# A change to a kernel

A Trainium2 kernel in raw Bass. Each change is traced through the code before it is run; then its result is given, and at the end why.

## The inputs

From the reference program:

~~~python
D_MODEL = 1024
BATCH = 1
SEQ = 512
DEPTH = 2
DEC_BATCH = 8
DEC_SEQ = 4
PAST_LEN = 1024
PAGE_SIZE = 128
N_A_LAYERS = DEPTH // 2
N_B_LAYERS = DEPTH - N_A_LAYERS
CHUNK = 128
A_WIDTH = 3 * D_MODEL // 4
A_GROUPS = 4
A_GROUP_DIM = A_WIDTH // A_GROUPS
MEM_TOKENS = 256
MEM_HEADS = 4
MEM_HEAD_DIM = 64
MEM_WIDTH = MEM_HEADS * MEM_HEAD_DIM
HEAD_DIM = 64
NSA_HEADS = A_WIDTH // HEAD_DIM
NSA_KV_HEADS = 4
GQA_GROUP = NSA_HEADS // NSA_KV_HEADS
NSA_WIDTH = NSA_HEADS * HEAD_DIM
KV_WIDTH = NSA_KV_HEADS * HEAD_DIM
N_BRANCH = 3
CMP_BLOCK = 32
CMP_STRIDE = 16
CMP_RATIO = CMP_BLOCK // CMP_STRIDE
CMP_HIDDEN = 2 * HEAD_DIM
SEL_BLOCK = 64
SEL_TOPK = 16
WINDOW = 512
SEL_Q_BLOCK = 32
ROPE_THETA = 500000.0
ROPE_DIM = HEAD_DIM // 4
D_FF = 4 * D_MODEL
DEEPNORM_ALPHA = (2.0 * DEPTH) ** 0.25
DEEPNORM_BETA = (8.0 * DEPTH) ** -0.25
LN_EPS = 1e-5
NEG = -1e30
FORCE_BONUS = 1e4
kernel_name = "yoco_gmlp_nsa_memory_decoder_step"
~~~

The reference program's inputs, by name, type and shape:

~~~text
x_prompt: float32 [1, 512, 1024]
x_sample: float32 [8, 4, 1024]
cache_cmp_kv: float32 [80, 128, 2, 4, 64]
cache_slc_kv: float32 [80, 128, 2, 4, 64]
cache_win_kv: float32 [8, 512, 2, 4, 64]
cache_mem_kv: float32 [2, 8, 256, 2, 4, 64]
page_table: int32 [8, 8]
mem_prompt: float32 [1, 256, 1024]
w_in_a: float32 [1, 1024, 1792]
ln_v_g: float32 [1, 768]
ln_v_b: float32 [1, 768]
w_spatial: float32 [1, 4, 128, 128]
b_spatial: float32 [1, 4, 128]
w_out_a: float32 [1, 1024, 1024]
w_in_b: float32 [1, 1024, 1060]
w_out_b: float32 [1, 1024, 1024]
w_kv_shared: float32 [1024, 1536]
cmp_pe: float32 [32, 2, 64]
w_phi1: float32 [32, 2, 64, 128]
w_phi2: float32 [2, 128, 64]
w_mem_kv: float32 [2, 1024, 512]
ln1_g: float32 [2, 1024]
ln1_b: float32 [2, 1024]
ln2_g: float32 [2, 1024]
ln2_b: float32 [2, 1024]
w_up: float32 [2, 1024, 4096]
w_down: float32 [2, 4096, 1024]
~~~

## The kernel

This version passes the check below. Parts that the changes do not touch are left out, as marked.

~~~python
from contextlib import ExitStack
import numpy as np
import concourse.bass as bass
from concourse import mybir
F32 = mybir.dt.float32
F32R = mybir.dt.float32r
I32 = mybir.dt.int32
ACT = mybir.ActivationFunctionType
ALU = mybir.AluOpType
AX = mybir.AxisListType.X
P = 128
D = 1024
KD = D // P
SEQ, NB, DEC = 512, 8, 4
SAMP = NB * DEC
TOK = SEQ + SAMP
HALF = TOK // 2
NQT = SEQ // P
NT = NQT + 1
AW = 768
# ... lines 21 to 100 left out
W_MEM, W_INA, W_OUTA, W_MLP0, W_KV, W_INB, W_OUTB, W_MLP1 = 0, 4, 11, 15, 47, 53, 58, 62
N_SLOTS = 94
T_MEM, T_INA, T_OUTA, T_MLP0 = 0, 8, 22, 30
T_KV = T_MLP0 + 2 * (16 + 8)
T_INB = T_KV + 30
T_OUTB = T_INB + 25
T_MLP1 = T_OUTB + 8
def build(nc, w, o, scratch):
    with ExitStack() as ctx:
# ... lines 110 to 120 left out
        ps = ctx.enter_context(nc.psum_tensor("ps", [P, 8, 512], F32))
# ... lines 122 to 193 left out
        tile_done = sem("tile_done")
# ... lines 195 to 219 left out
        def out_of(t):
            n = sum(x == dve_reads[t] for x in dve_reads[:t + 1])
            return (read_dve if dve_reads[t] else read_act), n
# ... lines 223 to 231 left out
        def split_hi(act, par, loaded_at, tiles_at, n):
            act.wait_ge(raw_in[par], loaded_at)
            if tiles_at is not None:
                act.wait_ge(tile_done, tiles_at)
            nc.scalar.activation(w_hi[:, par, 0:n], w_raw[:, par, 0:n], ACT.Copy).then_inc(hi_ready, 1)
# ... lines 237 to 253 left out
        def feature_tile(pe, par, bank, c0, nk, width, src_hi, src_lo, late=None):
# ... lines 255 to 266 left out
            mm.then_inc(tile_done, 1)
# ... lines 268 to 273 left out
        def pe_feature_slots(pe, s0, n_slots, t0):
            for s in range(s0, s0 + n_slots):
                pe.wait_ge(split_ready, s + 1)
                for n in range(2):
                    t = t0 + 2 * (s - s0) + n
                    if t >= 2:
                        pe.wait_ge(*out_of(t - 2))
                    feature_tile(pe, s % 2, 2 * (t % 2), P * n, KD, 256, xk(x_hi), xk(x_lo))
        def pe_token_slot(pe, s, t0, n_tok_tiles, a_hi, a_lo, width):
# ... lines 283 to 285 left out
            for j in range(n_tok_tiles):
                t = t0 + j
                if t >= 2:
                    pe.wait_ge(*out_of(t - 2))
# ... lines 290 to 379 left out
        def half_tile(pe, par, bank, c0, nk, width, src_hi, src_lo, half, midway=None):
            wv_hi = w_hi[:, par, 0:nk * width].rearrange("p (k c) -> p k c", c=width)
            wv_lo = w_lo[:, par, 0:nk * width].rearrange("p (k c) -> p k c", c=width)
            for k in range(nk):
# ... lines 384 to 387 left out
                for x, (lhsT, rhs) in enumerate(terms):
                    mm = nc.tensor.matmul(ps[:, bank, 0:HALF], lhsT, rhs, start=k == 0 and x == 0,
                                          stop=k == nk - 1 and x == 2)
            return mm
        def pe_tail(pe, j):
            tiles, per = tail_tiles(j), TAIL[j] // 2
            last = [W_OUTA + 2, W_MLP0 + 30, W_OUTB + 2, W_MLP1 + 30][j]
            if per == 2:
                nk, width, src_hi, src_lo = KD, 256, xk(x_hi), xk(x_lo)
            else:
                nk, width, src_hi, src_lo = 16, P, lambda k: h_hi[:, k, :], lambda k: h_lo[:, k, :]
            for i, (t, m) in enumerate(tiles):
                if i % per == 0:
                    pe.wait_ge(split_ready, last + i // per + 1)
                if i < 2:
                    pe.wait_ge(*out_of(t - 2))
                half_tile(pe, (last + i // per) % 2, tail_bank(j, i, 0), P * (i % per), nk, width, src_hi, src_lo,
                          0).then_inc(tail_done, 1)
            for i, (t, m) in enumerate(tiles):
# ... lines 407 to 411 left out
                half_tile(pe, (last + i // per) % 2, tail_bank(j, i, 1), P * (i % per), nk, width, src_hi, src_lo, 1,
                          midway).then_inc(tile_done, 1)
        def tail_square(act, j, i, half):
            t, m = tail_tiles(j)[i]
            ready = out_of(t) if half else (tail_read, tail_base(j) + i + 1)
            step = KD - TAIL[j] + half * TAIL[j] + i
            act_square(act, resid[:, m, cols_of(half)], step % 2, *ready, j + 1, step, cols_of(half))
        def tail_sums(pool, j, i, half):
            t, m = tail_tiles(j)[i]
            ready = out_of(t) if half else (tail_read, tail_base(j) + i + 1)
            step = KD - TAIL[j] + half * TAIL[j] + i
            pool_sums(pool, resid[:, m, cols_of(half)], step % 2, *ready, j + 1, step, cols_of(half))
        def tail_add(dve, j, i, half):
            t, m = tail_tiles(j)[i]
            r, out = resid[:, m, cols_of(half)], ps[:, tail_bank(j, i, half), 0:HALF]
            if half:
                dve.wait_ge(tile_done, t + 1)
# ... lines 429 to 442 left out
        def act_tail(act, j):
# ... lines 444 to 450 left out
            if nxt is not None:
# ... lines 452 to 457 left out
            if nxt is not None:
                act_split(act, nxt + 1)
            if j == 1:
                act_kv(act, 0)
                act_kv(act, 1)
# ... lines 463 to 488 left out
        def dve_norm(dve, j, half, between=None):
            cols = cols_of(half)
            for m in range(KD + 2):
                if m == 4 and between is not None:
# ... lines 493 to 505 left out
        def dve_tail(dve, j):
# ... lines 507 to 513 left out
            if nxt is not None:
# ... lines 515 to 519 left out
            if nxt is not None:
# ... lines 521 to 527 left out
        MLP_W, MLP_T = (W_MLP0, W_MLP1), (T_MLP0, T_MLP1)
# ... lines 529 to 535 left out
        def pe_mlp(pe, l):
            for h in range(2):
                s0, t0 = MLP_W[l] + 16 * h, MLP_T[l] + 24 * h
                up_read, down_read = out_of(t0)[1], out_of(t0 + 16)[1]
                def up(i, first, last):
# ... lines 541 to 543 left out
                    for e in range(2):
                        pe.wait_ge(split_ready, s0 + e + 1 + 2 * i)
                        for n in range(2):
                            pe.wait_ge(read_act, up_read + 2 * e + n - 2 + 4 * i)
                            feature_tile(pe, (s0 + e) % 2, 2 * ((t0 + n) % 2), P * n, KD, 256, xk(x_hi), xk(x_lo))
                def down(i, first, last):
# ... lines 550 to 552 left out
                    for e in range(2):
                        pe.wait_ge(split_ready, s0 + 8 + e + 1 + 2 * i)
                        pe.wait_ge(read_dve, down_read + e - 2 + 2 * i)
                        if first and e == 1:
                            pe.wait_ge(*out_of(t0 + 15))
                        feature_tile(pe, (s0 + e) % 2, 2 * ((t0 + e) % 2), 0, 16, P,
                                     lambda k: h_hi[:, k, :], lambda k: h_lo[:, k, :],
                                     (13, 32 * l + 16 * h + 16) if first and e == 0 else None)
                def first_slots():
                    def normed(half, midway=None):
                        par = s0 % 2
                        wv_hi, wv_lo = (x[:, par, :].rearrange("p (k c) -> p k c", c=256) for x in (w_hi, w_lo))
                        for k in range(KD):
                            if midway is not None and k == 4:
                                midway()
                            pe.wait_ge(ln_lo, half_no(2 * l, half) + k + 1)
                            for n in range(2):
# ... lines 570 to 572 left out
                                for x, (lhsT, rhs) in enumerate(terms):
                                    mm = nc.tensor.matmul(ps[:, 2 * ((t0 + n) % 2) + half, 0:HALF], lhsT, rhs,
                                                          start=k == 0 and x == 0, stop=k == KD - 1 and x == 2)
                                if half == 1 and k == KD - 1:
                                    mm.then_inc(tile_done, 1)
# ... lines 578 to 580 left out
                    for n in range(2):
                        half_tile(pe, (s0 + 1) % 2, 4 + 2 * ((t0 + n) % 2), P * n, KD, 256, xk(x_hi), xk(x_lo), 0)
                    normed(1)
                    for n in range(2):
                        half_tile(pe, (s0 + 1) % 2, 5 + 2 * ((t0 + n) % 2), P * n, KD, 256, xk(x_hi), xk(x_lo),
                                  1).then_inc(tile_done, 1)
                pe.wait_ge(*out_of(t0 - 1))
                each(pe, 4, up, False, h == 0)
                pe.wait_ge(*out_of(t0 + 14))
                pe.wait_ge(h_lo_ready, 32 * l + 16 * h + 13)
                each(pe, 4, down, h == 1, True)
        def act_mlp(act, l):
            for h in range(2):
                s0, t0, q0 = MLP_W[l] + 16 * h, MLP_T[l] + 24 * h, 32 * l + 16 * h
# ... lines 595 to 597 left out
                def up(i, first, last):
                    for e in range(2):
                        if not (first and e == 0):
                            split(i, e, 0, t0 + 2 * e + 4 * i)
                        for n in range(2):
                            t, q = t0 + 2 * e + n, q0 + 2 * e + n
                            act.wait_ge(tile_done, t + 1 + 4 * i)
                            act.wait_ge(sq_h_ready, max(q - 1, 0) + 4 * i)
                            bank = 2 * (t % 2) + (4 if first and e == 1 else 0)
                            nc.scalar.activation(halves(tmp[:, n, :]), ps[:, bank:bank + 2, 0:HALF],
                                                 ACT.Relu).then_inc(read_act, 1)
                            act.wait_ge(read_act, out_of(t)[1] + 4 * i)
                            nc.scalar.activation(h_hi[:, bass.ds(4 * i + 2 * e + n, 1), :], tmp[:, n:n + 1, :],
                                                 ACT.Square).then_inc(h_hi_ready, 1)
                def down(i, first, last):
                    for e in range(2):
                        if not (last and e == 1):
                            split(i, e, 8, t0 + 16 + e + 2 * i)
                        if last:
                            continue
                        if h == 1:
                            t = t0 + 16 + e
                            act_square(act, resid[:, bass.ds(2 * i + e, 1), :], e, read_dve, out_of(t)[1] + 2 * i,
# ... lines 621 to 623 left out
        def dve_mlp(dve, l):
            for h in range(2):
                s0, t0, q0 = MLP_W[l] + 16 * h, MLP_T[l] + 24 * h, 32 * l + 16 * h
# ... lines 627 to 637 left out
                def down(i, first, last):
                    for e in range(2):
# ... lines 640 to 643 left out
                        t = t0 + 16 + e
                        dve.wait_ge(tile_done, t + 1 + 2 * i)
# ... lines 646 to 654 left out
        def pool_mlp(pool, l):
            pool_clear_sums(pool, 2 * l + 2)
            for h in range(2):
                t0, q0 = MLP_T[l] + 24 * h, 32 * l + 16 * h
                def up(i, first, last):
                    for e in range(2):
                        for n in range(2):
                            t, q = t0 + 2 * e + n, q0 + 2 * e + n
                            pool.wait_ge(read_act, out_of(t)[1] + 4 * i)
# ... lines 664 to 666 left out
                def down(i, first, last):
                    if last:
                        return
                    for e in range(2):
                        pool_sums(pool, resid[:, bass.ds(2 * i + e, 1), :].rearrange("p a t -> p (a t)"), e,
                                  read_dve, out_of(t0 + 16 + e)[1] + 2 * i, 2 * l + 2, 2 * i + e)
# ... lines 673 to 685 left out
                def down(i, first, last):
                    for e in range(2):
                        s = s0 + 8 + e
                        sp.wait_ge(split_ready, s - 1 + 2 * i)
                        dst = w_raw[:, s % 2, :].rearrange("p (k c) -> p k c", c=P)
                        rows = m_down[h * FF // 2:(h + 1) * FF // 2, bass.ds(P * e + 2 * P * i, P)]
                        sp.dma_start(dst, rows.rearrange("(k p) n -> p k n", p=P)).then_inc(raw_in[s % 2], 16)
                each(sp, 4, up, False)
                each(sp, 4, down, False)
        def sp_slots(sp, s0, n):
# ... lines 696 to 701 stand in the diff
        x_whole = sem("x_whole")
        rows_clear = sem("rows_clear")
        small_in = sem("small_in")
        pages_in = sem("pages_in")
        first_page_in = sem("first_page_in")
        more_consts_in = sem("more_consts_in")
        half_in = sem("half_in")
        phi1_in = sem("phi1_in")
        phi1_b_in = sem("phi1_b_in")
# ... lines 711 to 797 left out
        def pe_turn_group(pe, raw, n, n_str, first_wait):
            c, s = n // 8 % 2, n % 8
            at = raw[0:n_str, 0:STRIDE * ROW].rearrange("p (s e x) -> p s e x", s=8, e=2)
# ... lines 801 to 818 left out
        def act_turn_hi(act, n0, n1):
            for n in range(n0, n1):
# ... lines 821 to 823 left out
                for src, hi, _ in turn_views(n):
                    ins = nc.scalar.activation(hi, src, ACT.Copy)
# ... lines 826 to 859 left out
        def compress_copy(eng, who, dst):
            for c in range(2):
                for s in range(8):
# ... lines 863 to 866 left out
                    for e in range(2):
                        for hp in range(2):
                            src = ps[HD * hp:HD * hp + HD, 2 + n % 4, 64 * e:64 * (e + 1)].rearrange("p (g n) -> p g n", g=2)
                            to = dst[HD * e:HD * e + HD, c, s, :].rearrange("p (g h n) -> p g h n", g=2, h=2)[:, :, hp, :]
                            ins = nc.scalar.activation(to, src, ACT.Copy) if who == "act" else nc.vector.tensor_copy(to, src)
# ... lines 872 to 951 left out
        def act_stage0(act):
            def phi(c):
                act.wait_ge(phi1_values_in if c else phi1_in, 32)
                nc.scalar.activation(phi_tiles(phi_hi)[:, :, c, :], phi_tiles(phi_raw)[:, :, c, :], ACT.Copy).then_inc(phi_hi_ready, 1)
# ... lines 956 to 971 left out
        def dve_stage0(dve):
            def phi(c):
                dve.wait_ge(phi_hi_ready, c + 1)
                lo, raw, hi = (phi_tiles(t)[:, :, c, :] for t in (phi_lo, phi_raw, phi_hi))
                nc.vector.tensor_tensor(lo, raw, hi.bitcast(F32), ALU.subtract).then_inc(phi_ready[c], 1)
# ... lines 977 to 1037 left out
        def pool_stage1(pool):
            pool.wait_ge(turned, 48)
            pool.dma_start(x_rows[:, 0:4, :], w["x_prompt"][0].rearrange("(j p) d -> p j d", p=P)).then_inc(rows_in, 16)
            pool.dma_start(x_rows[0:SAMP, 4, :], w["x_sample"].rearrange("b t d -> (b t) d")).then_inc(rows_in, 16)
# ... lines 1042 to 1064 left out
        def act_stage1(act):
            for n in range(10, 14):
                act.wait_ge(x_turned, n + 1)
                k = 4 * (n % 2)
                nc.scalar.activation(m_hi[:, k:k + 4, (n - 10) // 2 * P:((n - 10) // 2 + 1) * P],
                                     ps[:, 4 + n % 4, :].rearrange("p (k m) -> p k m", k=4), ACT.Copy).then_inc(mem_hi_ready, 1)
            for s in range(W_MEM, W_MEM + 4):
# ... lines 1072 to 1075 left out
                if s in (W_MEM + 1, W_MEM + 2):
                    k = s - W_MEM - 1
                    nc.scalar.activation(x3(x_hi)[:, 4 * k:4 * k + 4, :], resid[:, 4 * k:4 * k + 4, :],
                                         ACT.Copy).then_inc(x_hi_ready, 1)
                for j in range(2):
                    t = 2 * s + j
                    act.wait_ge(tile_done, t + 1)
                    nc.scalar.activation(mkv[:, s // 2, j, 256 * (s % 2):256 * (s % 2) + 256],
                                         ps[:, 2 * (t % 2), 0:256], ACT.Copy).then_inc(read_act, 1)
            meet(act, 1)
        def dve_stage1(dve):
            for n in range(14):
                dve.wait_ge(x_turned, n + 1)
                k = 4 * (n % 2)
                bank = ps[:, 4 + n % 4, :]
                if n < 10:
                    m, c = (P, P * (n // 2)) if n < 8 else (SAMP, SEQ)
                    nc.vector.tensor_copy(resid[:, k:k + 4, c:c + m],
                                          bank[:, 0:4 * m].rearrange("p (k m) -> p k m", k=4)).then_inc(x_read, 1)
# ... lines 1095 to 1132 left out
        def pe_att(pe, att, sm, before=no_prep):
# ... lines 1134 to 1174 left out
        def att_copy(eng, e, att, sm, v):
# ... lines 1176 to 1182 left out
            if e == 0:
                nc.scalar.activation(dst, src, ACT.Copy).then_inc(sm["pt_act"], 1)
            else:
                nc.vector.tensor_copy(dst, src).then_inc(sm["pt_dve"], 1)
        def act_att(act, att, sm, before):
            duos, outs, done = att["duos"], att["outs"], 0
            for k in range(len(duos) + VALUE_LAG + 1):
# ... lines 1190 to 1205 left out
                while done < len(outs) and outs[done]["duo"] < k - VALUE_LAG:
# ... lines 1207 to 1209 left out
                    nc.scalar.activation(x["hi"], src.rearrange("p (a t) -> p a t", a=x["hi"].shape[1]),
                                         ACT.Copy).then_inc(sm["hi"], 1)
# ... lines 1212 to 1269 left out
        def act_samples(act, k0):
            nc.scalar.activation(x3(x_hi)[:, k0:KD, SEQ:TOK], o_s[:, k0:KD, :], ACT.Copy).then_inc(samples_hi, 1)
# ... lines 1272 to 1335 left out
        def act_mem_key(act, M, sm, b):
# ... lines 1337 to 1339 left out
            nc.scalar.activation(M["kt"][:, b % 2, :, :], ps[:, M["key_bank"] + b % 2, :].rearrange("p (t m) -> p t m", t=2),
                                 ACT.Copy).then_inc(sm["kt_ready"], 1)
# ... lines 1342 to 1345 left out
        def act_mem_sums(act, M, sm):
            act.wait_ge(sm["summed"], M["past"]["summed"] + 1)
            nc.scalar.activation(M["sums"][:, 0:8 * P].rearrange("p (b c) -> p b c", b=2), ps[0:8, 0:2, :],
                                 ACT.Copy).then_inc(sm["exp_done"], 1)
# ... lines 1350 to 1415 left out
        def mem_att(qt, kt, rows):
            duos, outs = [], []
            for tt in range(2):
                for i in range(NQT):
                    def scores(bank, tt=tt, i=i):
                        for e in range(2):
                            half = slice(HD * e, HD * e + HD)
                            yield ps[:, bank + e, 0:MEM], qt[half, tt, i * P:(i + 1) * P], kt[half, tt, :], True, True
                    duos.append({"block": None, "prepared": 0, "scores": scores, "n": MEM, "gate": None, "nth": len(duos), "pos": i,
                                 "free_at": max(len(duos) - PT_PLACES + 1, 0), "out": tt, "first": i == 0, "opens": i == 0, "last": i == NQT - 1, "blocks": lambda bank: (),
# ... lines 1426 to 1435 left out
        def pool_stage2(pool):
# ... lines 1437 to 1442 left out
            pool.wait_ge(*out_of(7))
# ... lines 1444 to 1451 left out
            for m in range(KA):
                pool_sums(pool, v_t[:, m, :], m % 2, *out_of(T_INA + KA + m), 0, m)
# ... lines 1454 to 1462 left out
        def pe_stage2(pe):
# ... lines 1464 to 1470 left out
            for g in range(4):
                mm = nc.tensor.matmul(ps[0:SAMP, 6, 4 * g:4 * g + 4], cst[0:DEC, C_REP:C_REP + SAMP], wst[0:DEC, g, 0:DEC],
# ... lines 1473 to 1476 left out
            pe.wait_ge(*out_of(T_OUTA - 1))
            pe_mem_keys(pe, MA, mem_a)
            pe.wait_ge(v_normed, KA)
            for n in range(10):
                j, part = n // 2, n % 2
                m = P if j < 4 else SAMP
# ... lines 1483 to 1490 left out
            for n in range(KA):
                if n >= 2:
                    pe.wait_ge(mix_read, n - 1)
                for g, pp in group_parts(n):
                    cols = slice(n * P + pp.start, n * P + pp.stop)
                    for j in range(NQT):
                        nc.tensor.matmul(ps[pp, 2 * (n % 2), j * P:(j + 1) * P], v_rows[:, j, cols], wst[:, g, :],
                                         start=True, stop=True)
                    mm = nc.tensor.matmul(ps[pp, 2 * (n % 2) + 1, 0:SAMP], v_rows[0:SAMP, 4, cols], wbd[:, g, :],
# ... lines 1500 to 1520 left out
        def act_stage2(act):
            for s in range(W_INA, W_INA + 7):
                act_split(act, s + 1)
                for n in range(2):
                    t = T_INA + 2 * (s - W_INA) + n
                    x = t - T_INA
                    act.wait_ge(tile_done, t + 1)
                    dst = (u_t[:, x, :] if x < KA else v_t[:, x - KA, :] if x < 2 * KA else qm_a[:, x - 2 * KA, :])
                    nc.scalar.activation(halves(dst), pair(t), ACT.Gelu_apprx_tanh if x < 2 * KA else ACT.Copy).then_inc(read_act, 1)
                    if KA <= x < 2 * KA:
                        act_square(act, v_t[:, x - KA, :], x % 2, *out_of(t), 0, x - KA)
# ... lines 1532 to 1541 left out
            for n in range(KA):
                act.wait_ge(gated, n + 1)
                nc.scalar.activation(x_tile(x_hi, n), u_t[:, n, :], ACT.Copy).then_inc(gated_hi, 1)
# ... lines 1545 to 1548 left out
        def dve_stage2(dve):
# ... lines 1550 to 1556 left out
            for g in range(4):
                ins = nc.vector.tensor_tensor(wbd[:, g, :].rearrange("p (b t) -> p b t", b=NB),
                                              strided(ps[0:SAMP, 6, 4 * g:4 * g + 1], (0, NB), (1, DEC)),
                                              strided(cst[0:SAMP, C_BD:C_BD + 1], (1, NB), (0, DEC)), ALU.mult)
            ins.then_inc(wbd_ready, 1)
            dve.wait_ge(*out_of(T_OUTA - 1))
# ... lines 1563 to 1573 left out
            for n in range(10):
                j, part = n // 2, n % 2
                m = P if j < 4 else SAMP
                dve.wait_ge(vt_turned, n + 1)
                width = 512 if part == 0 else AW - 512
                nc.vector.tensor_copy(v_rows[0:m, j, 512 * part:512 * part + width],
                                      ps[0:m, 4 + n % 4, 0:width]).then_inc(vt_read, 1)
# ... lines 1581 to 1584 left out
            for n in range(KA):
                dve.wait_ge(mixed, n + 1)
                for g, pp in group_parts(n):
                    nc.vector.tensor_tensor(v_t[pp, n, 0:SEQ].rearrange("p (j t) -> p j t", j=NQT),
                                            ps[pp, 2 * (n % 2), :].rearrange("p (j t) -> p j t", j=NQT),
                                            strided(bsp[pp, g, 0:1], (0, NQT), (1, P)), ALU.add)
                    ins = nc.vector.tensor_tensor(v_t[pp, n, SEQ:TOK].rearrange("p (b t) -> p b t", b=NB),
                                                  ps[pp, 2 * (n % 2) + 1, 0:SAMP].rearrange("p (b t) -> p b t", b=NB),
# ... lines 1593 to 1611 left out
        def sp_stage2(sp):
            sp.wait_ge(tile_done, tiles_through(W_OUTA - 1))
# ... lines 1614 to 1616 left out
            sp.dma_start(o["gmlp_v"][0].rearrange("b t c -> (b t) c"), v_rows[0:SAMP, 4, :]).then_inc(v_out, 16)
# ... lines 1618 to 1620 left out
        def act_out(act, l):
            s0, t0 = (W_OUTA, T_OUTA) if l == 0 else (W_OUTB, T_OUTB)
            for s in range(s0, s0 + 2):
                act_split(act, s + 1)
                for n in range(2):
                    m = 2 * (s - s0) + n
                    act_square(act, resid[:, m, :], m % 2, *out_of(t0 + m), 2 * l + 1, m)
            act_split(act, s0 + 3)
            act_tail(act, 2 * l)
        def dve_out(dve, l):
            s0, t0 = (W_OUTA, T_OUTA) if l == 0 else (W_OUTB, T_OUTB)
            for s in range(s0, s0 + 2):
                dve_split(dve, s + 1)
                for n in range(2):
                    m = 2 * (s - s0) + n
                    dve.wait_ge(tile_done, t0 + m + 1)
                    if l:
                        dve.wait_ge(ln_whole, 16 * 2)
                    nc.vector.scalar_tensor_tensor(out=halves(resid[:, m, :]), in0=halves(resid[:, m, :]), scalar=ALPHA,
                                                   in1=pair(t0 + m), op0=ALU.mult, op1=ALU.add).then_inc(read_dve, 1)
            dve_split(dve, s0 + 3)
            dve_tail(dve, 2 * l)
        def pool_out(pool, l):
            t0 = T_OUTA if l == 0 else T_OUTB
            pool_clear_sums(pool, 2 * l + 1)
            for m in range(4):
                pool_sums(pool, resid[:, m, :], m % 2, *out_of(t0 + m), 2 * l + 1, m)
# ... lines 1648 to 1657 left out
        k_rows = region(arena, 3840, 2, 5, 256)
# ... lines 1659 to 1685 left out
        def turn_list():
            def key_groups(br, buf):
                gr = [[(k_rows[:, buf, j, pr * P:(pr + 1) * P], P, j * P) for j in range(NQT)] for pr in range(2)]
                return gr + [[(k_rows[0:SAMP, buf, NQT, pr * P:(pr + 1) * P], SAMP, pr * SAMP) for pr in range(2)]]
            q = [[(q_rows[:, j, x * P:(x + 1) * P], P, j * P) for j in range(NQT)] for x in range(KA)]
            q += [[(q_rows[0:SAMP, NQT, x * P:(x + 1) * P], SAMP, x * SAMP) for x in range(KA)]]
            m = [[(gm[:, j, 36 + tt * P:36 + (tt + 1) * P], P, j * P) for j in range(NQT)] for tt in range(2)]
            m += [[(gm[0:SAMP, NQT, 36 + tt * P:36 + (tt + 1) * P], SAMP, tt * SAMP) for tt in range(2)]]
# ... lines 1694 to 1702 left out
                for src, m, c in group:
                    mm = nc.tensor.transpose(ps[:, 4 + n % 4, c:c + m], src, ident[0:m, 0:m])
                mm.then_inc(heads_turned, 1)
        def act_turned(act, x, dsts):
            for i, (dst, cols) in enumerate(dsts):
                n = turn_base(x) + i
                act.wait_ge(heads_turned, n + 1)
                src = ps[:, 4 + n % 4, 0:cols]
                if len(dst.shape) == 3:
                    src = src.rearrange("p (a t) -> p a t", t=SAMP)
# ... lines 1713 to 1719 stand in the diff
            def place(p):
                return ps[:, kv_bank(p), 0:256]
            def terms_of(c, j, k):
                wv_hi, wv_lo = (x[:, (W_KV + c) % 2, :].rearrange("p (k c) -> p k c", c=256) for x in (w_hi, w_lo))
                return split_terms(x_tok(x_hi)(k, j), x_tok(x_lo)(k, j), wv_hi[:, k, :], wv_lo[:, k, :])
            def normed(p0, half, midway=None):
                for k in range(KD):
                    if midway is not None and k == 4:
                        midway()
                    pe.wait_ge(ln_lo, half_no(1, half) + k + 1)
                    for p in (p0, p0 + 1):
                        for x, (lhsT, rhs) in enumerate(terms_of(*KV_FIRST[p], k)):
                            mm = nc.tensor.matmul(place(p), lhsT, rhs, start=k == 0 and x == 0, stop=k == KD - 1 and x == 2)
                        if k == KD - 1:
                            mm.then_inc(tile_done, 1)
            def plain(p):
                if p >= 4:
                    pe.wait_ge(*out_of(T_KV + p - 4))
                product(place(p), [y for k in range(KD) for y in terms_of(*KV_FIRST[p], k)], tile_done)
            pe.wait_ge(*out_of(T_KV - 1))
            pe.wait_ge(split_ready, W_KV + 1)
            normed(0, 0, lambda: pe_ln_half(pe, 1, 1))
            pe.wait_ge(split_ready, W_KV + 2)
            plain(2)
# ... lines 1744 to 1769 stand in the diff
                    pe.wait_ge(roped, 2)
                    pe_turn(pe, 0)
            for c in range(5):
                pe_rows_slot(pe, W_INB + c, T_INB + 5 * c, IN_B[c][1])
                if c == 0:
                    pe.wait_ge(roped, 3)
                    pe_turn(pe, 1)
            pe.wait_ge(roped, 4)
            pe_turn(pe, 2)
            pe_turn(pe, 3)
            meet(pe, 3)
        def act_kv(act, p):
# ... lines 1782 to 1797 stand in the diff
                    act.wait_ge(kv_out[0 if c == 2 else 1], 32)
                rows = v_bank[:, :, c // 2 - 1, :] if c in (3, 5) else k_rows[:, {0: 0, 1: 1, 2: 0, 4: 1}[c], :, :]
                act_samples_slot(act, T_KV + 5 * c, 256, lambda c0, c1: rows[0:SAMP, NQT, c0:c1])
                for j in range(NQT):
                    t = T_KV + 5 * c + 1 + j
                    act.wait_ge(tile_done, t + 1)
                    nc.scalar.activation(rows[:, j, :], ps[:, 2 * (t % 2), 0:256], ACT.Copy).then_inc(read_act, 1)
                if c == 3:
                    act_turned(act, 0, key_dsts(1))
            for c in range(5):
                if c < 4:
                    act_split(act, W_INB + c + 1)
                if c == 0:
                    act.wait_ge(rows_clear, 2)
                if c < 3:
                    act_samples_slot(act, T_INB + 5 * c, 256, lambda c0, c1: q_rows[0:SAMP, NQT, q_place(4 * c + c0 // HD) * HD:
                                                                                    (q_place(4 * c + c0 // HD) + 1) * HD])
                else:
                    act_samples_slot(act, T_INB + 5 * c, 146, lambda c0, c1: gm[0:SAMP, NQT, 146 * (c - 3) + c0:146 * (c - 3) + c1])
                for j in range(NQT):
                    t = T_INB + 5 * c + 1 + j
                    act.wait_ge(tile_done, t + 1)
                    if c < 3:
                        for first, n in Q_RUNS[c]:
                            to, at = q_place(first), 64 * (first - 4 * c)
                            ins = nc.scalar.activation(strided(q_rows[:, j, to * HD:to * HD + 1], (2 * HD, n), (1, HD)),
                                                       ps[:, 2 * (t % 2), at:at + n * HD].rearrange("p (h d) -> p h d", d=HD),
                                                       ACT.Copy)
                    else:
                        ins = nc.scalar.activation(gm[:, j, 146 * (c - 3):146 * (c - 2)], ps[:, 2 * (t % 2), 0:146], ACT.Copy)
# ... lines 1828 to 1830 left out
                if c == 3:
                    act.wait_ge(*out_of(T_INB + 19))
                    nc.scalar.activation(gm[:, :, 0:36], gm[:, :, 0:36], ACT.Sigmoid).then_inc(gates_ready, 1)
            act_turned(act, 2, [(q_t[:, x, 0:SEQ], SEQ) for x in range(KA)] + [(q_t[:, :, SEQ:TOK], KA * SAMP)])
            act_turned(act, 3, [(qm_b[:, x, 0:SEQ], SEQ) for x in range(2)] + [(qm_b[:, :, SEQ:TOK], 2 * SAMP)])
            meet(act, 3)
        def dve_stage3(dve):
            dve.wait_ge(ln_lo, half_no(1, 1) + KD)
            nc.vector.tensor_tensor(x_samples, x3(x_hi)[:, :, SEQ:TOK].bitcast(F32), x3(x_lo)[:, :, SEQ:TOK].bitcast(F32),
                                    ALU.add).then_inc(x_whole, 1)
            for c in range(6):
                if c:
                    dve_split(dve, W_KV + c + 1)
                if c % 2 == 0:
                    dve.wait_ge(*out_of(T_KV + (5 * c + 4 if c else 6)))
                    rope(dve, k_rows[:, {0: 0, 2: 0, 4: 1}[c], :, :], 256, NG)
            for c in range(4):
                dve_split(dve, W_INB + c + 1)
                if c == 2:
                    dve.wait_ge(*out_of(T_INB + 14))
                    rope(dve, q_rows, AW, NH)
            dve.wait_ge(heads_read, turn_base(2) + KA + 1)
            dve.wait_ge(q_bd_clear, 1)
            for g in range(NG):
                e, pr = g % 2, g // 2
                src = strided(q_t[HD * e:HD * e + HD, pr * GQ, SEQ:SEQ + 1], (DEC, NB), (TOK, GQ), (1, DEC))
                dst = strided(q_bd[HD * e:HD * e + HD, pr, 0, 12 * g:12 * g + 1], (QROWS, NB), (DEC, GQ), (1, DEC))
                nc.vector.tensor_copy(dst, src)
            meet(dve, 3)
        def pool_stage3(pool):
            nc.gpsimd.memset(q_bd[:, :, :, :], 0.0).then_inc(q_bd_clear, 1)
            pool.wait_ge(tile_done, T_KV)
            nc.gpsimd.memset(q_rows[:, NQT, :], 0.0).then_inc(rows_clear, 1)
            nc.gpsimd.memset(gm[:, NQT, 0:36], 0.0).then_inc(rows_clear, 1)
            names = ("cmp", "slc", "win")
            for c in range(6):
                br, kv = c // 2, c % 2
                if kv == 0:
                    pool.wait_ge(roped, br + 1)
                else:
                    pool.wait_ge(*out_of(T_KV + 5 * c + 4))
                src = v_bank[:, :, br - 1, :] if c in (3, 5) else k_rows[:, {0: 0, 1: 1, 2: 0, 4: 1}[c], :, :]
                done = kv_out[c] if c < 2 else outputs
                pool.dma_start(o[names[br] + "_p"].rearrange("(j p) v x -> v p j x", p=P)[kv], src[:, 0:4, :]).then_inc(done, 16)
                if br < 2:
                    dst = o[names[br] + "_s"][:, kv, :]
                    pool.dma_start(dst, src[0:SAMP, NQT, :]).then_inc(done, 16)
                else:
                    for b in range(NB):
                        pool.dma_start(o["win_s"][b, 512 - DEC:512, kv, :], src[DEC * b:DEC * b + DEC, NQT, :]).then_inc(outputs, 16)
# ... lines 1881 to 1884 left out
            pool.dma_start(scratch, gm[0:SAMP, NQT, 0:36]).then_inc(gates_out, 16)
# ... lines 1886 to 1928 left out
        p_new = region(walt, 4608, 2, SAMP, parts=QROWS)
# ... lines 1930 to 1933 left out
        pt_n = region(walt, 5248, 2, QROWS, parts=SAMP)
# ... lines 1935 to 1950 left out
        def nsa_att(duos, outs):
            def block_duo(p):
                def scores(bank):
                    for e in range(2):
                        yield (ps[:, bank + e, 0:384].rearrange("p (r i n) -> p r i n", i=NQT, n=32), ident_r,
                               strided(cmp_r[:, 0:1], (0, GQ), (32, NQT), (1, 32)), True, False)
                    for i in range(NQT):
                        for r in range(GQ):
                            at, q = 32 * (NQT * r + i), slice(i * P, (i + 1) * P)
                            for x, (a, b) in enumerate(((q_hi[p][:, r, q], kc_hi[:, p, :]), (q_hi[p][:, r, q], kc_lo[:, p, :]),
                                                        (q_lo[:, GQ * p + r, q], kc_hi[:, p, :]))):
                                for e in range(2):
                                    half = slice(HD * e, HD * e + HD)
                                    yield ps[:, bank + e, at:at + 32], a[half], b[half], False, x == 2
                older = [k for k, u in enumerate(duos) if u["block"] is not None]
                duos.append({"block": p, "prepared": PREP_SMALL + PREP_PAIR * (p + 1), "scores": scores, "n": 384,
                             "gate": strided(gm[:, 0, 18 * p:18 * p + 1], (9, 2), (3, GQ), (292, NQT)),
                             "free_at": 2 * NQT if p else 0, "turned": 2 * older[0] + 2 if older else 0})
            def tile_duo(p, i, br, r):
                n = P * (i + 1)
                def scores(bank):
                    q = slice(i * P, (i + 1) * P)
                    for x, (a, b) in enumerate(((q_hi[p][:, r, q], k_hi[p][:, br, 0:n]), (q_hi[p][:, r, q], k_lo[:, br, p, 0:n]),
                                                (q_lo[:, GQ * p + r, q], k_hi[p][:, br, 0:n]))):
                        for e in range(2):
                            half = slice(HD * e, HD * e + HD)
                            yield ps[:, bank + e, 0:n], a[half], b[half], x == 0, False
                    for h in range(2):
                        for e in range(2):
                            half = slice(HD * e, HD * e + HD)
                            yield ps[:, bank + e, n - P + HD * h:n], halves_r[half, h, 0, :], halves_r[half, h, 1, HD * h:P], False, h == 1
# ... lines 1982 to 1988 left out
            def block_values(p, i):
                def values(bank):
                    rows = slice(32 * i, 32 * i + 32)
                    for e in range(2):
                        at = HD * (2 * p + e)
                        yield ps[HD * e:HD * e + HD, bank, 0:GQ * P], vc_p[rows, at:at + HD], ptc[p][rows, e, :, :]
# ... lines 1995 to 2008 left out
            for n, u in enumerate(x for x in duos if x["block"] is None):
                u["nth"], u["free_at"] = n, max(n - PT_PLACES + 1, 0)
            return duos, outs
        def att_b():
            duos, outs = nsa_att(*mem_att(qm_b, km_b, mkv_b))
            p_b, pc = region(lnbuf, 0, 3, 2, 512), region(arena, 5632, 768)
            return {"duos": duos, "outs": outs,
                    "p": lambda u, k, e: pc[:, 384 * e:384 * e + 384] if u["block"] is not None else p_b[:, k % 3, e, 0:u["n"]],
# ... lines 2017 to 2026 left out
        def act_prep(act, k):
            if k == 0:
                nc.scalar.activation(kc_hi, kc_p[:, :, :], ACT.Copy)
                nc.scalar.activation(ident_r, ident, ACT.Copy)
                nc.scalar.activation(cmp_r, cst[:, C_CMP:C_CMP + P], ACT.Copy).then_inc(prep_hi, 1)
            if k in (5, 6):
                for e in range(2):
                    h = k - 5
                    nc.scalar.activation(halves_r[HD * e:HD * e + HD, h, :, :],
                                         strided(cst[HD * h:HD * h + HD, C_ID:C_ID + 1], (C_CAUS + 384 - C_ID, 2), (1, P)),
                                         ACT.Copy).then_inc(halves_ready, 1)
            for p, x in prep_steps(k):
                hi, raw, _, scale = prep_part(p, x)
                nc.scalar.activation(hi, raw, ACT.Copy, scale=scale).then_inc(prep_hi, 1)
        def dve_prep(dve, k):
# ... lines 2042 to 2044 left out
            for p, x in prep_steps(k):
                hi, raw, lo, scale = prep_part(p, x)
                dve.wait_ge(prep_hi, PREP_SMALL + PREP_PAIR * p + x + 1)
                nc.vector.scalar_tensor_tensor(out=lo, in0=raw, scalar=scale, in1=hi.bitcast(F32), op0=ALU.mult,
                                               op1=ALU.subtract).then_inc(prep_ready, 1)
        slc_rows = w["cache_slc_kv"].rearrange("n (a s) c h d -> (n a) (s c h d)", s=8)
        def v_parts(place, rows, n):
            raw, split = (x.rearrange("p (s x) -> p s x", s=n) for x in (place, rows[:, :]))
            return raw[:, :, 256:512], split[:, :, 0:256], split[:, :, 256:512]
# ... lines 2054 to 2245 left out
        def s_copy(eng, who, b, xs):
            for x in xs:
# ... lines 2248 to 2253 left out
                bank = ps[:, 4 + n % 3, :]
# ... lines 2255 to 2264 left out
        def act_stage4(act):
# ... lines 2266 to 2276 left out
            def move_sums(b):
# ... lines 2278 to 2280 left out
                nc.scalar.activation(sums_s[:, b % 2, :], ps[0:112, 7, 256 * (b % 2):256 * (b % 2) + 256],
                                     ACT.Copy).then_inc(s_moved, 1)
            def v_high(b):
# ... lines 2284 to 2286 left out
                for raw, hi, _ in (win_v(b), slc_v(b)):
                    nc.scalar.activation(hi, raw, ACT.Copy).then_inc(s_v_hi, 1)
# ... lines 2289 to 2435 left out
        def pe_stage5(pe):
            pe_ln_half(pe, 3, 1)
            pe.wait_ge(*out_of(T_MLP1 + 47))
# ... lines 2439 to 2453 left out
        def sp_stage5(sp):
# ... lines 2455 to 2458 left out
            sp.dma_start(o["y_s"], y_rows[0:SAMP, NQT, :]).then_inc(outputs_sp, 16)
            sp.wait_ge(outputs, 32 + OUT_STAGE3)
            sp.wait_ge(outputs_sp, 16 * (NB + NQT + 1))
# ... lines 2462 to 2562 left out
~~~

## The check

Each version is built for the chip and then run in the instruction-level simulator with its race detector on. The run must end, and the outputs must be finite and agree with the reference within bounds. A version can fail by a data race, a semaphore race, a deadlock, NaN or inf, wrong values, a read of memory that it has not written, or a refusal by the build. The simulator fills memory that was never written with NaN and refuses most reads of bytes that still belong to an earlier tile.

## Change 1, to the kernel above

~~~diff
--- before.py
+++ after.py
@@ -696,6 +696,8 @@
             for s in range(s0, s0 + n):
                 if s >= 2:
                     sp.wait_ge(split_ready, s - 1)
+                if W_KV + 2 <= s < W_KV + 4:
+                    sp.wait_ge(tile_done, T_KV + 7 + s - 2 - W_KV)
                 if W_KV + 4 <= s < W_INB + 7:
                     sp.wait_ge(tile_done, T_KV + 5 * (s - 2 - W_KV) + 1)
                 load_slot(sp, s, slots[s])
@@ -1713,7 +1715,7 @@
                 nc.scalar.activation(dst, src, ACT.Copy).then_inc(heads_read, 1)
         def key_dsts(br):
             return [(k_t[:, br - 1, pr, 0:SEQ], SEQ) for pr in range(2)] + [(k_t[:, br - 1, :, SEQ:TOK], 2 * SAMP)]
-        KV_FIRST = [(0, 0), (0, 1), (1, 0), (1, 1), (0, 2), (0, 3), (0, 4), (1, 2), (1, 3), (1, 4)]
+        KV_FIRST = [(0, 0), (0, 1), (1, 0), (1, 1), (0, 2), (0, 3), (0, 4), (1, 4), (1, 2), (1, 3)]
         def kv_bank(p):
             return 2 * (p % 2) + p // 2 % 2
         def pe_kv_first(pe):
@@ -1744,26 +1746,29 @@
             plain(3)
             pe.wait_ge(*out_of(T_KV + 1))
             normed(4, 1)
-            for p in range(6, 10):
+            pe.wait_ge(x_whole, 1)
+            for c in range(2):
+                pe.wait_ge(*out_of(T_KV + c + 2))
+                pe_samples(W_KV + c, kv_bank(6 + c), 256)
+            for p in range(8, 10):
                 plain(p)
         x_samples = region(mean, 0, KD, SAMP)
         def quarters(width):
             return [(g, c, min(c + -(-width // 4), width)) for g, c in enumerate(range(0, width, -(-width // 4)))]
-        def pe_samples_slot(pe, s, t, width):
-            pe.wait_ge(*out_of(t - 2))
+        def pe_samples(s, bank, width):
             raw = w_raw[:, s % 2, 0:KD * width].rearrange("p (k c) -> p k c", c=width)
             for k in range(KD):
                 for g, c0, c1 in quarters(width):
-                    mm = nc.tensor.matmul(ps[SAMP * g:SAMP * g + SAMP, 2 * (t % 2), 0:c1 - c0], x_samples[:, k, :], raw[:, k, c0:c1],
+                    mm = nc.tensor.matmul(ps[SAMP * g:SAMP * g + SAMP, bank, 0:c1 - c0], x_samples[:, k, :], raw[:, k, c0:c1],
                                           start=k == 0, stop=k == KD - 1, skip_group_check=True)
             mm.then_inc(tile_done, 1)
         def pe_rows_slot(pe, s, t0, width):
             pe.wait_ge(split_ready, s + 1)
-            pe_samples_slot(pe, s, t0, width)
+            pe.wait_ge(*out_of(t0 - 2))
+            pe_samples(s, 2 * (t0 % 2), width)
             pe_token_slot(pe, s, t0 + 1, NQT, x_tok(x_hi), x_tok(x_lo), width)
         def pe_stage3(pe):
             pe_kv_first(pe)
-            pe.wait_ge(x_whole, 1)
             for c in range(2, 6):
                 pe_rows_slot(pe, W_KV + c, T_KV + 5 * c, 256)
                 if c == 3:
@@ -1782,16 +1787,20 @@
             c, j = KV_FIRST[p]
             act.wait_ge(tile_done, T_KV + p + 1)
             nc.scalar.activation(k_rows[:, c, j, :], ps[:, kv_bank(p), 0:256], ACT.Copy).then_inc(read_act, 1)
-        def act_samples_slot(act, t, width, place):
+        def act_samples_slot(act, t, width, place, bank=None):
             act.wait_ge(tile_done, t + 1)
+            bank = 2 * (t % 2) if bank is None else bank
             for g, c0, c1 in quarters(width):
-                ins = nc.scalar.activation(place(c0, c1), ps[SAMP * g:SAMP * g + SAMP, 2 * (t % 2), 0:c1 - c0], ACT.Copy)
+                ins = nc.scalar.activation(place(c0, c1), ps[SAMP * g:SAMP * g + SAMP, bank, 0:c1 - c0], ACT.Copy)
             ins.then_inc(read_act, 1)
         def act_stage3(act):
             for p in range(2, 10):
-                if p == 7:
+                if p == 9:
                     act_split(act, W_KV + 2)
-                act_kv(act, p)
+                if p in (6, 7):
+                    act_samples_slot(act, T_KV + p, 256, lambda c0, c1: k_rows[0:SAMP, p - 6, NQT, c0:c1], kv_bank(p))
+                else:
+                    act_kv(act, p)
             for c in range(2, 6):
                 act_split(act, W_KV + c + 1)
                 if c in (2, 4):
~~~

### Trace

1. Hunks in order.
   - `sp_slots`: slots `W_KV + 2` and `W_KV + 3` gain a `tile_done` wait before their load into `w_raw`.
   - `KV_FIRST`: (1, 4) moves from position 9 to 7; (1, 2) and (1, 3) move to 8 and 9.
   - `pe_kv_first`: positions 6 and 7 become `pe_samples` after an `x_whole` wait; only 8 and 9 stay `plain`.
   - `pe_samples_slot` becomes `pe_samples(s, bank, width)`, and its wait moves into `pe_rows_slot`.
   - `pe_stage3` loses its `x_whole` wait.
   - `act_samples_slot` gains `bank`. In `act_stage3`, positions 6 and 7 use it, and `act_split(act, W_KV + 2)` moves from before 7 to before 9.

2. Numbers. `T_KV` = 30 + 48 = 78 and `W_KV` = 47. Slot 47 has parity 1, slot 48 parity 0, slot 49 parity 1 and slot 50 parity 0. `kv_bank` for p = 0..9 gives 0, 2, 1, 3, 0, 2, 1, 3, 0, 2.

3. Can a load overwrite raw weights that the new matmuls still read? `pe_samples(W_KV + 0, ...)` reads `w_raw[:, 1]` as tile 84, and its last matmul takes `tile_done` to 85. The load of slot 49 waits for 78 + 7 + 0 = 85. Tile 85 reads `w_raw[:, 0]` and takes the count to 86; slot 50 waits for 78 + 7 + 1 = 86. Slot 51 still waits for 78 + 10 + 1 = 89, which is tile 88, the sample tile of slot 49. Every count belongs to the right reader, and matmuls complete in program order.

4. Have the raw bytes arrived when PE reads them? PE waits for `split_ready` at `W_KV + 1` before position 0 and at `W_KV + 2` before position 2. `split_hi` waits for `raw_in[par]`, then raises `hi_ready`. The DVE split body is left out, but its output already supplied positions 0 to 5. Splitting reads `w_raw`; no printed line of the split changes it.

5. Is `x_samples` ready? It is written by the DVE add `x3(x_hi) + x3(x_lo)` after `ln_lo` reaches `half_no(1, 1) + KD`, with `.then_inc(x_whole, 1)`. The new `pe.wait_ge(x_whole, 1)` stands directly before the first `pe_samples`, and later sample tiles follow it on PE. The removed wait is therefore replaced by an earlier one. DVE issues that add at the head of `dve_stage3`, before any wait on tile 84, and `normed(4, 1)` needs the same `ln_lo` counts. No cycle arises there.

6. PSUM reuse. For c = 0, PE waits for `out_of(T_KV + 2)` and writes bank 1, whose earlier owner is position 2. For c = 1 it waits for `out_of(T_KV + 3)` and writes bank 3, owned by position 3. Position 8 waits for position 4 on bank 0, and position 9 for position 5 on bank 2. Then `pe_rows_slot` with t0 = 88 waits for `out_of(86)` and writes bank 0, just read for position 8. Tile 89 waits for `out_of(87)` and writes bank 2. Each bank is evacuated before its next write.

7. Accumulation flags. Four groups write partitions 32g to 32g + 31, columns 0:64, each with `start=k == 0`. The Trainium skill's PSUM page says the bits are cleared per bank and written quadrant, so one group's start leaves the other three alone. Each group has 8 matmuls, k = 0..7, into its own quadrant. The operands are 128 x 32 stationary and 128 x 64 moving, the form already used for later slots.

8. ACT side. For p = 6, `act_samples_slot(act, 84, 256, ..., 1)` waits for `tile_done` 85, copies from four quadrants of bank 1 to `k_rows[0:SAMP, 0, NQT, c0:c1]`, and increments `read_act` once on the last. For p = 7 it waits for 86, reads bank 3 and writes index 1. The lambda's `p` is evaluated inside the call, before p advances. ACT is a strict FIFO queue, so the count on the last copy covers the first three. The total stays one increment per tile, so `out_of` remains aligned.

9. Does delaying the split deadlock? ACT reaches it after position 8. It needs slot 49's load, which SP issues at `tile_done` 85, a count ACT has already passed at position 6. PE's position 9 waits only for `out_of(83)`, already delivered; PE asks for `split_ready` 50 after position 9. DVE ropes after `out_of(T_KV + 6)`, then splits slot 49. The chain advances. The tile count inside `act_split` is left out; the last reader of slot 47's high part is now position 5, earlier than the former position 6, so a count set for the old order remains sufficient. Slot 48's last split reader is still position 9.

10. Consumers of `k_rows`. The rope of index 0 waits for `out_of(T_KV + 6)`: tiles (0,0), (0,1), (0,2), (0,3), (0,4) sit at 0, 1, 4, 5, 6, all covered. The pool's output for c = 1 waits for `out_of(T_KV + 9)`, covering 2, 3, 7, 8, 9. Both hold.

11. Which partitions are written? Formerly `act_kv` for j = 4 copied `ps[:, kv_bank(p), 0:256]`, all 128 partitions, into `k_rows[:, c, 4, :]`. Now only partitions 0:32 are written. `rope(dve, k_rows[:, 0, :, :], 256, NG)` is handed all 128. The rows 32:128 of arena words 4864:5120 and 6144:6400 now hold whatever came before. Does this reach an output? `key_groups` takes `k_rows[0:SAMP, buf, NQT, ...]`, and the DMAs take `src[0:SAMP, NQT, :]`. Elementwise work leaves partitions separate, so used results are untouched.

12. Could that read meet never-written bytes? `q_rows[:, NQT, :]` and `gm[:, NQT, 0:36]` are cleared by pool for what looks like this very reason, while `k_rows` is not. The definition of `arena` and the body of `rope` are left out. The evidence on aliasing is indirect. `w_raw`, `w_hi`, `w_lo` take 3 x 2 x 2048 = 12288 words, `x_hi`, `x_lo`, `resid` 2 x 4448 + 4352 = 13248, and `h_hi`, `h_lo` 2 x 8704 = 17408: 42944 of about 53,200 usable words. The stage 2 tiles (`u_t`, `v_t`, `v_rows`: 10368 more), caches and constants hardly fit without overlap. The pool clear of `q_rows` waits for `tile_done` at `T_KV`, the end of MLP0, which suits memory that the MLP reads. Overlap with fully written, finite activations is thus likely, though no printed line proves it.

13. Ordering of that stale region, if it holds MLP data: its PE readers precede tile 84, ACT waits for tile 84, and DVE waits for ACT's read count. Rope's read and write therefore follow the old accesses.

14. Weighing. Semaphore counts, banks, raw slot lifetimes and row values all close. The riskiest new access is PE's read of `w_raw` for slots 47 and 48, closed by `sp.wait_ge(tile_done, T_KV + 7 + s - 2 - W_KV)`. The open point is rope over partitions 32:128 of the sample row, which would give NaN or an unwritten read if the arena words were untouched. The forecast is a pass, with that doubt kept.

Verdict before the run: it passes the check (chance of passing: 70 in 100).

### Result

The version read memory that it had not written, or went out of bounds.

~~~text
RuntimeError: Attempt to read data for sbuf tensor arena_56 (id: 13) accessed memory that's potentially conflicting with
  - h_hi_57 (line 117, 
~~~

## Trying a fix

The message, cut after "line 117, ", refuses a read through arena_56 of bytes that belong to h_hi_57. Step 12 expected such an overlap and took it as safe because the values are finite, but it is ownership that the simulator refuses. The change replaced 128-partition copies of (0, 4) and (1, 4) with copies into `k_rows[0:SAMP, p - 6, NQT, c0:c1]`. Partitions 32 to 127 of both sample rows are therefore not written through `arena` by those copies, yet `rope` takes all partitions of index 0 (c = 0, 2) and index 1 (c = 4); its left-out body likely reads them all. Both rows need a write before ACT's copies. Pool already clears `q_rows` and `gm` after `tile_done` reaches `T_KV`, when MLP0's `h_hi` reads are over, so the clear belongs there.

~~~diff
--- before.py
+++ after.py
@@ -1798,4 +1798,6 @@
                 if p == 9:
                     act_split(act, W_KV + 2)
+                if p == 6:
+                    act.wait_ge(rows_clear, 3)
                 if p in (6, 7):
                     act_samples_slot(act, T_KV + p, 256, lambda c0, c1: k_rows[0:SAMP, p - 6, NQT, c0:c1], kv_bank(p))
@@ -1818,5 +1820,5 @@
                     act_split(act, W_INB + c + 1)
                 if c == 0:
-                    act.wait_ge(rows_clear, 2)
+                    act.wait_ge(rows_clear, 3)
                 if c < 3:
                     act_samples_slot(act, T_INB + 5 * c, 256, lambda c0, c1: q_rows[0:SAMP, NQT, q_place(4 * c + c0 // HD) * HD:
@@ -1872,4 +1874,5 @@
             nc.gpsimd.memset(q_rows[:, NQT, :], 0.0).then_inc(rows_clear, 1)
             nc.gpsimd.memset(gm[:, NQT, 0:36], 0.0).then_inc(rows_clear, 1)
+            nc.gpsimd.memset(k_rows[:, :, NQT, :], 0.0).then_inc(rows_clear, 1)
             names = ("cmp", "slc", "win")
             for c in range(6):
~~~

The memset gives both sample rows arena-owned zeros on every partition. ACT waits for all three clears before its first sample copy, and `rope` waits for ACT's count, so both follow the memset. Pool waits only for `tile_done` at `T_KV`, which needs neither copy, so no cycle arises. The risks are another left-out use of these words or of `rows_clear`, and a fault in the new matmuls that the refused read hid. A pass is likely. Chance of passing: 82 in 100.

The patched version passed the check.

The run confirms that clearing both sample rows before ACT's copies cures the fault; the patched version was not run on a chip. The change's sample matmuls stay. Placing the `k_rows` clear last makes ACT at position 6 wait also for the `q_rows` and `gm` clears, which those copies do not need. No run tested the clear of index 1 alone, and the try guessed at `rope`'s left-out body.

## Why change 1 failed

The rule comes from the check: most reads are refused when their bytes still belong to an earlier tile. In the passing kernel `act_kv` covered both sample rows on all 128 partitions, which also protected the later ropes, whose slots refill only `rows[0:SAMP, NQT, c0:c1]`.

On a chip the stale rows likely do no harm: the Trainium skill's VectorE page makes each partition lane independent, and the printed users take `[0:SAMP, ...]`.

The trace in hindsight. Step 12 looked at the deciding read and wrongly took it as safe. It reasoned that "Overlap with fully written, finite activations is thus likely" and treated that as comfort, testing only for bytes never written. The very overlap inferred there was the failure. Step 11 had already found the likely reader, whose body is left out and which the printed part of the message does not name, the lost 128-partition write and the right arena words; its finding that used results stay untouched speaks to values, not to the ownership rule. Step 12 had also noticed that `q_rows[:, NQT, :]` and `gm[:, NQT, 0:36]` are cleared while `k_rows` is not, and the patched version passes with that clear added. Step 13 argued that the accesses are ordered, but order does not transfer ownership of bytes. Step 14 kept the doubt only for "untouched" words, again omitting bytes still owned by another tile.

To carry over. When a full-partition write into an aliased buffer is narrowed to some partitions, list every later read that still reaches a partition the write no longer covers. Finite bytes that still belong to an earlier tile fail this check in most reads, just as unwritten bytes do.
